# A change to a kernel

A Trainium2 kernel in Tile. Each change is traced through the code before it is run; then its result is given, and at the end why.

## The inputs

From the reference program:

~~~python
D_MODEL = 1024
BATCH = 1
SEQ = 256
DEPTH = 2
N_A_LAYERS = DEPTH // 2
N_B_LAYERS = DEPTH - N_A_LAYERS
N_DENSE = (DEPTH + 1) // 2
N_MOE = DEPTH // 2
CONV_K = 31
N_HEADS = 16
HEAD_DIM = D_MODEL // N_HEADS
MOBA_BLOCK = 256
MOBA_TOPK = 3
Q_CHUNK = 32
D_FF = ((8 * D_MODEL // 3 + 255) // 256) * 256
N_EXPERTS = 8
TOP_K_EXPERTS = 2
D_FF_EXPERT = 7 * D_MODEL // 2
ALPHA = (2.0 * DEPTH) ** 0.25
BETA = (8.0 * DEPTH) ** -0.25
LN_EPS = 1e-5
NEG_INF = -1e30
ADA_INIT = 0.5
kernel_name = "yoco_conformer_moba_deepnorm_moe"
_drawn_inputs = setup_inputs
def setup_inputs(seed: int = 0) -> dict:
    key = jax.random.key(seed)
    ks = jax.random.split(key, 32)
    D = D_MODEL
    def nrm(k, shape, std):
        return jax.random.normal(k, shape, dtype=jnp.float32) * std
    return {
        "x": nrm(ks[0], (BATCH, SEQ, D), 1.0),
        "c": nrm(ks[1], (BATCH, D), 1.0),
        "ada_w": nrm(ks[2], (DEPTH, D, 6 * D), ADA_INIT * D ** -0.5),
        "ada_b": nrm(ks[3], (DEPTH, 6 * D), 0.01),
        "ln_g": 1.0 + nrm(ks[4], (DEPTH, 2, D), 0.05),
        "ln_b": nrm(ks[5], (DEPTH, 2, D), 0.01),
        "conv_in_w": nrm(ks[6], (N_A_LAYERS, D, 2 * D), D ** -0.5),
        "conv_in_b": nrm(ks[7], (N_A_LAYERS, 2 * D), 0.01),
        "conv_dw_w": nrm(ks[8], (N_A_LAYERS, CONV_K, D), CONV_K ** -0.5),
        "conv_dw_b": nrm(ks[9], (N_A_LAYERS, D), 0.01),
        "conv_norm_g": 1.0 + nrm(ks[10], (N_A_LAYERS, D), 0.05),
        "conv_norm_b": nrm(ks[11], (N_A_LAYERS, D), 0.01),
        "conv_out_w": nrm(ks[12], (N_A_LAYERS, D, D), BETA * D ** -0.5),
        "conv_out_b": nrm(ks[13], (N_A_LAYERS, D), 0.01),
        "kv_ada_w": nrm(ks[14], (D, 2 * D), ADA_INIT * D ** -0.5),
        "kv_ada_b": nrm(ks[15], (2 * D,), 0.01),
        "w_kv": nrm(ks[16], (D, 2 * D), D ** -0.5),
        "w_q": nrm(ks[17], (N_B_LAYERS, D, D), D ** -0.5),
        "w_o": nrm(ks[18], (N_B_LAYERS, D, D), BETA * D ** -0.5),
        "ffn_w13": nrm(ks[19], (N_DENSE, D, 2 * D_FF), D ** -0.5),
        "ffn_w2": nrm(ks[20], (N_DENSE, D_FF, D), BETA * D_FF ** -0.5),
        "router_w": nrm(ks[21], (N_MOE, D, N_EXPERTS), D ** -0.5),
        "router_b": nrm(ks[22], (N_MOE, N_EXPERTS), 0.01),
        "moe_w13": nrm(ks[23], (N_MOE, N_EXPERTS, D, 2 * D_FF_EXPERT), D ** -0.5),
        "moe_w2": nrm(ks[24], (N_MOE, N_EXPERTS, D_FF_EXPERT, D), BETA * D_FF_EXPERT ** -0.5),
    }
def setup_inputs(seed=0):
    import zlib
    import numpy as np
    out = dict(_drawn_inputs(seed))
    spreads = {}
    factors = {'ada_b': 3.382,
     'conv_in_b': 5.185,
     'conv_dw_b': 4.795,
     'conv_norm_g': 2.732,
     'conv_norm_b': 20.804,
     'conv_out_b': 3.24,
     'kv_ada_b': 5.922,
     'router_b': 3.058}
    for name, (base, spread) in spreads.items():
        noise = np.random.default_rng([zlib.crc32(name.encode()), seed]).standard_normal(out[name].shape)
        drawn = base * np.exp(spread * noise) if base else spread * noise
        out[name] = jnp.asarray(drawn.astype(out[name].dtype))
    for name, factor in factors.items():
        out[name] = (out[name] * factor).astype(out[name].dtype)
    return out
~~~

## The kernel

This version passes the check below. Parts that the changes do not touch are left out, as marked.

~~~python
import math
from contextlib import ExitStack
import numpy as np
import concourse.bass as bass
import concourse.tile as tile
from concourse import mybir
from concourse.masks import make_identity
from concourse._compat import with_exitstack
F32 = mybir.dt.float32
F32R = mybir.dt.float32r
I32 = mybir.dt.int32
U32 = mybir.dt.uint32
AF = mybir.ActivationFunctionType
ALU = mybir.AluOpType
AX = mybir.AxisListType
P = 128
D = 1024
KB = D // P
S = 256
NT = S // P
CK = 31
H = 16
DH = 64
FF = 2816
NE = 8
FE = 3584
CAP = 128
ALPHA = (2.0 * 2) ** 0.25
EPS = 1e-5
SLOPES = [2.0 ** (-8.0 * (h + 1) / H) for h in range(H)]
MASKED = 2.56e32
_INS = ["x", "c", "ada_w", "ada_b", "ln_g", "ln_b", "conv_in_w", "conv_in_b", "conv_dw_w", "conv_dw_b",
        "conv_norm_g", "conv_norm_b", "conv_out_w", "conv_out_b", "kv_ada_w", "kv_ada_b", "w_kv", "w_q",
        "w_o", "ffn_w13", "ffn_w2", "router_w", "router_b", "moe_w13", "moe_w2"]
CONV_VECTOR = (((0, 0, CK), (2, 0, CK)), ((4, 0, CK), (5, 14, CK), (7, 24, CK)))
LN_ADD = ((1, 1),)
CONV_POOL = ((1, 0, CK), (3, 0, CK), (5, 0, 14))
CONV_TENSOR = ((6, 0, CK), (7, 0, 24))
@with_exitstack
def build(ctx: ExitStack, tc: tile.TileContext, a: dict, dbg: dict | None = None):
    nc = tc.nc
    cpool = ctx.enter_context(tc.tile_pool(name="cpool", bufs=1))
    wraw = ctx.enter_context(tc.tile_pool(name="wraw", bufs=6))
    wsp = ctx.enter_context(tc.tile_pool(name="wsp", bufs=3))
    act = ctx.enter_context(tc.tile_pool(name="act", bufs=1))
    tmp = ctx.enter_context(tc.tile_pool(name="tmp", bufs=2))
    small = ctx.enter_context(tc.tile_pool(name="small", bufs=2))
    psum = ctx.enter_context(tc.tile_pool(name="psum", bufs=4, space=bass.MemoryType.PSUM))
    def dump(name, ap):
        if dbg is not None and name in dbg:
            nc.sync.dma_start(dbg[name], ap)
    def after(*ins):
        stack = ExitStack()
        for i in ins:
            stack.enter_context(tc.issue_after(i.ins))
        return stack
    def mmps(name):
        return psum.tile([P, 512], F32, tag="mm", name=name, bufs=3)
    def accps(name):
        return psum.tile([P, 512], F32, tag="acc", name=name)
    def sideps(name):
        return psum.tile([P, 512], F32, tag="side", name=name, bufs=1)
    crows = small.tile([KB, P], F32, tag="crows", name="crows", bufs=1)
    nc.sync.dma_start(crows[:], a["c"][0].rearrange("(k p) -> k p", p=P))
    dwrows = tmp.tile([124, 2, P], F32, tag="g32", name="dwrows")
    nc.scalar.dma_start(dwrows[:], a["conv_dw_w"][0].rearrange("j (k p) -> (j k) p", p=P)
                        .rearrange("(u r) p -> r u p", u=2))
    ident = cpool.tile([P, P], F32, name="ident")
    make_identity(nc, ident)
    ones = cpool.tile([P, P], F32, name="ones")
    nc.gpsimd.memset(ones[:], 1.0)
    eps = cpool.tile([P, 1], F32, name="eps")
    nc.gpsimd.memset(eps[:], EPS)
    ps = mmps("ps_c")
    nc.tensor.transpose(ps[:, :KB], crows[:], ident[:KB, :KB])
    cact = cpool.tile([P, KB], F32, name="cact")
    nc.scalar.activation(cact[:], ps[:, :KB], AF.Sigmoid)
    nc.vector.tensor_tensor(cact[:], cact[:], ps[:, :KB], op=ALU.mult)
    crep = cpool.tile([P, KB, 32], F32, name="crep")
    nc.vector.tensor_copy(crep[:], cact[:, :, None].to_broadcast([P, KB, 32]))
    rows = tmp.tile([104, P], F32, tag="h32", name="rows")
# ... lines 82 to 88 left out
    dwT = cpool.tile([P, CK * KB], F32, name="dwT")
    ps = mmps("ps_dw")
    for u in range(2):
        nc.tensor.transpose(ps[:, u * 124:(u + 1) * 124], dwrows[:, u, :], ident[:124, :124])
    nc.vector.tensor_copy(dwT[:], ps[:, :248])
    C_IN_B, C_DW_B, C_NG, C_NB, C_LNG, C_LNB = 0, 16, 24, 32, 40, 72
    xtm = act.tile([P, NT, D], F32, tag="xtm", name="xtm")
    def columns():
        cols = cpool.tile([P, 104], F32, name="cols")
        ps = mmps("ps_cols")
        nc.tensor.transpose(ps[:, :104], rows[:], ident[:104, :104])
        nc.vector.tensor_copy(cols[:], ps[:, :104])
        return cols
    spare = {"cout1": ("ab", 2), "cout2": ("ab", 2), "cout3": ("big0", 1), "e2_0_256": ("cd", 4), "eu0_1024_0": ("cd", 4), "eu0_1024_1": ("xtm", 1)}
    def load(src, shape, name, parts=1):
        if name in spare:
            tag, bufs = spare.pop(name)
            t = act.tile([P] + list(shape), F32, tag=tag, name=name, bufs=bufs)
        else:
            t = wraw.tile([P] + list(shape), F32, tag="raw", name=name)
        n = shape[0] // parts
        for i in range(parts):
            last_load[:] = [nc.sync.dma_start(t[:, i * n:(i + 1) * n], src[:, i * n:(i + 1) * n])]
        return t
    last_load = []
    last_split, last_mm, last_norm, last_gt = [], [], [], []
    def split(raw, shape, name, spare=False, parts=1, gates=(), sub=None):
        if spare:
            hi, lo = [act.tile([P] + list(shape), F32R, tag="cd", name=f"{name}_{u}", bufs=4) for u in "hl"]
        else:
            hi = wsp.tile([P] + list(shape), F32R, tag="whi", name=name + "_h")
            lo = wsp.tile([P] + list(shape), F32R, tag="wlo", name=name + "_l")
        n = shape[0] // parts
        for i in range(parts):
            ks = slice(i * n, (i + 1) * n)
            with after(*(gates[i] if gates else ())):
                ia = nc.scalar.activation(hi[:, ks], raw[:, ks], AF.Copy)
                iv = (sub or nc.vector).tensor_tensor(lo[:, ks], raw[:, ks], hi[:, ks].bitcast(F32), op=ALU.subtract)
        last_split[:] = [ia, iv]
        return hi, lo
    def wtile(src, shape, name, spare=False, parts=1, gates=()):
        return split(load(src, shape, name, 1 if gates else parts), shape, name, spare, parts, gates)
    def mm3(out, l, r, start, stop):
        (lh, ll), (rh, rl) = l, r
        nc.tensor.matmul(out, lh, rh, start=start, stop=False)
        nc.tensor.matmul(out, ll, rh, start=False, stop=False)
        return nc.tensor.matmul(out, lh, rl, start=False, stop=stop)
    class Ada:
        def __init__(self, w, b, name):
            self.w, self.b, self.name, self.k, self.raw, self.sum = w, b, name, [0, 0], {}, {}
            self.ps = sideps(name + "_ps")
        def fetch(self, h, n=KB // 2):
            for q in range(self.k[h], min(KB // 2, self.k[h] + n)):
                if (h, q) not in self.raw:
                    self.raw[h, q] = load(self.w[q * 2 * P:(q + 1) * 2 * P, h * D:(h + 1) * D]
                                          .rearrange("(j p) n -> p j n", p=P), [2, D], f"{self.name}_w{h}{q}",
                                              2 if (self.name, h, q) == ("e00", 0, 3) else 1)
        def step(self, h, n=KB // 2):
            self.fetch(h, n)
            for q in range(self.k[h], min(KB // 2, self.k[h] + n)):
                raw = self.raw.pop((h, q))
                for j in range(2):
                    for g in range(4):
                        nc.tensor.matmul(self.ps[32 * g:32 * g + 32, h * 256:(h + 1) * 256], crep[:, 2 * q + j, :],
                                         raw[:, j, g * 256:(g + 1) * 256], start=(q == 0 and j == 0),
                                         stop=(q == KB // 2 - 1 and j == 1))
            self.k[h] = min(KB // 2, self.k[h] + n)
        def vstep(self, h, n=KB // 2):
            self.fetch(h, n)
            for q in range(self.k[h], min(KB // 2, self.k[h] + n)):
                raw = self.raw.pop((h, q))
                for j in range(2):
                    w, c = raw[:, j, :], cact[:, 2 * q + j:2 * q + j + 1]
                    if h not in self.sum:
                        self.sum[h] = tmp.tile([P, D], F32, tag="gm", name=f"{self.name}_s{h}"), q
                        nc.vector.tensor_scalar(self.sum[h][0][:], w, c, None, op0=ALU.mult)
                    else:
                        s = self.sum[h][0]
                        nc.vector.scalar_tensor_tensor(s[:], w, c, s[:], op0=ALU.mult, op1=ALU.add)
            self.k[h] = min(KB // 2, self.k[h] + n)
        def done(self, h):
            self.step(h)
            if h in self.sum:
                s, q = self.sum.pop(h)
                for g in range(4):
                    nc.tensor.matmul(self.ps[32 * g:32 * g + 32, h * 256:(h + 1) * 256], ones[:, :32],
                                     s[:, g * 256:(g + 1) * 256], start=(q == 0), stop=True)
            bias = tmp.tile([P, 256], F32, tag="adab", name=f"{self.name}_b{h}", bufs=2)
            nc.sync.dma_start(bias[:], self.b[h * D:(h + 1) * D].rearrange("(g n) -> g n", g=4)[:, None, :]
                              .to_broadcast([4, 32, 256]))
            e = small.tile([P, 256], F32, tag="adae", name=f"{self.name}_e{h}", bufs=2)
            nc.vector.tensor_tensor(e[:], self.ps[:, h * 256:(h + 1) * 256], bias[:], op=ALU.add)
            return e
    def ada_cols(e, name):
        c = small.tile([P, KB], F32, tag="adac", name=name + "_c", bufs=9)
        ps = mmps(name + "_tr")
        for m in range(2):
            nc.tensor.transpose(ps[:, m * P:(m + 1) * P], e[:, m * P:(m + 1) * P], ident[:])
        nc.vector.tensor_copy(c[:].rearrange("p (g m) -> p g m", g=4),
                              ps[:, :2 * P].rearrange("p (m g r) -> p g m r", m=2, g=4)[:, :, :, 0])
        return c
    def row_parts(e, name, bank=mmps):
        for g in range(4):
            ps = bank(f"{name}_ps{g}")
            gs = slice(32 * g, 32 * g + 1)
            nc.tensor.matmul(ps[:, :256], ones[gs, :], e[gs, :], start=True, stop=True)
            yield slice(g * 256, (g + 1) * 256), ps[:, :256]
    def gate_row(e, name, bank=mmps):
        r = act.tile([P, D], F32, tag="grow", name=name, bufs=1)
        for sl, ps in row_parts(e, name, bank):
            nc.scalar.activation(r[:, sl], ps, AF.Copy, bias=1.0)
        return r
    def row_bcast(src, name, tag="row", bufs=2):
        r = act.tile([P, D], F32, tag=tag, name=name, bufs=bufs)
        nc.sync.dma_start(r[:], src[None, :].to_broadcast([P, D]))
        return r
    def affine(sc, sh, ln, name):
        A = small.tile([P, KB], F32, tag="affA", name=name + "_A", bufs=4)
        B = small.tile([P, KB], F32, tag="affB", name=name + "_B", bufs=4)
        if ln is None:
            nc.vector.tensor_scalar(A[:], sc, 1.0, None, op0=ALU.add)
            nc.vector.tensor_copy(B[:], sh)
        else:
            g = cols[:, C_LNG + 8 * ln:C_LNG + 8 * ln + 8]
            b = cols[:, C_LNB + 8 * ln:C_LNB + 8 * ln + 8]
            nc.vector.scalar_tensor_tensor(A[:], sc, 1.0, g, op0=ALU.add, op1=ALU.mult)
            nc.vector.scalar_tensor_tensor(B[:], sc, 1.0, b, op0=ALU.add, op1=ALU.mult)
            nc.vector.tensor_tensor(B[:], B[:], sh, op=ALU.add)
        return A, B
    def pair8(name, tag, shape=(KB, S)):
        n = {"ab": 2, "cd": 4}[tag]
        return [act.tile([P] + list(shape), F32R, tag=tag, name=f"{name}_{u}", bufs=n) for u in "hl"]
    def to_dmajor(src, name):
        pss = [accps(f"{name}_tr{q}") for q in range(KB // 2)]
        for t in range(NT):
            for q in range(KB // 2):
                for j in range(2):
                    k = 2 * q + j
                    tr = nc.tensor.transpose(pss[q][:, j * S + t * P:j * S + (t + 1) * P],
                                             src[:, t, k * P:(k + 1) * P], ident[:])
        last_mm[:] = [tr]
        return pss
    def modulate(pss, aff, name, tag):
        (A, B), (hh, hl) = aff, pair8(name, tag)
        for q, ps in enumerate(pss):
            h32 = tmp.tile([P, 2, S], F32, tag="h32", name=f"{name}_f{q}")
            ks = slice(2 * q, 2 * q + 2)
            for j in range(2):
                k = 2 * q + j
                la = nc.scalar.activation(h32[:, j, :], ps[:, j * S:(j + 1) * S], AF.Identity,
                                          scale=A[:, k:k + 1], bias=B[:, k:k + 1])
            nc.vector.tensor_copy(hh[:, ks, :], h32[:])
            lv = nc.vector.tensor_tensor(hl[:, ks, :], h32[:], hh[:, ks, :].bitcast(F32), op=ALU.subtract)
        return (hh, hl), (la, lv)
    def rstd_of(var, name, n=1, out=None):
        w = small.tile([P, 3, n], F32, tag=f"lnw{n}", name=name + "_w")
        v, t, r = w[:, 0], w[:, 1], w[:, 2]
        nc.scalar.activation(t, var, AF.Sqrt, bias=eps[:, 0:1])
        nc.vector.tensor_scalar(v, var, EPS, -0.5, op0=ALU.add, op1=ALU.mult)
        nc.vector.reciprocal(r, t)
        if n == 1:
            nc.vector.scalar_tensor_tensor(t, r, v, r, op0=ALU.mult, op1=ALU.mult)
        else:
            nc.vector.tensor_tensor(t, r, r, op=ALU.mult)
            nc.vector.tensor_tensor(t, t, v, op=ALU.mult)
        to = r if out is None else out
        nc.vector.scalar_tensor_tensor(to, t, 1.5, r, op0=ALU.add, op1=ALU.mult)
        return to
    def post_ln(acc, G, XB, name):
        xhat = act.tile([P, NT, D], F32, tag="big0", name=name)
        for t in range(NT):
            st = small.tile([P, 2, 6], F32, tag="bnst", name=f"{name}_st{t}")
            for n in range(2):
                sl = slice(n * 512, (n + 1) * 512)
                nc.vector.tensor_tensor(xhat[:, t, sl], acc[t][n][:], G[:, sl], op=ALU.mult)
                (nc.vector if (t, n) in LN_ADD else nc.gpsimd).tensor_tensor(xhat[:, t, sl], xhat[:, t, sl],
                                                                            XB[:, t, sl], op=ALU.add)
                nc.vector.bn_stats(st[:, n, :], xhat[:, t, sl])
            mv = small.tile([P, 2], F32, tag="bnmv", name=f"{name}_mv{t}")
            nc.vector.bn_aggr(mv[:], st[:])
            r = rstd_of(mv[:, 1:2], f"{name}_{t}")
            h = D if t == NT - 1 else 0
            nmr = small.tile([P, 1], F32, tag="bnnm", name=f"{name}_nm{t}")
            if h < D:
                nc.vector.scalar_tensor_tensor(nmr[:], mv[:, 0:1], -1.0, r, op0=ALU.mult, op1=ALU.mult)
                nc.scalar.activation(xhat[:, t, h:], xhat[:, t, h:], AF.Identity, scale=r, bias=nmr[:])
            if h > 0:
                last_norm[:] = [nc.vector.tensor_scalar(xhat[:, t, :h], xhat[:, t, :h], mv[:, 0:1], r,
                                                        op0=ALU.subtract, op1=ALU.mult)]
        return xhat
    def ln_rows(ln):
        l, i = divmod(ln, 2)
        return row_bcast(a["ln_g"][l, i], f"lng{ln}"), row_bcast(a["ln_b"][l, i], f"lnb{ln}")
    def next_xb(xhat, rows, name):
        xb = act.tile([P, NT, D], F32, tag="xtm", name=name)
# ... lines 284 to 289 left out
        for t in range(NT):
            for n in range(2):
                ns = slice(n * 512, (n + 1) * 512)
                nc.vector.scalar_tensor_tensor(xb[:, t, ns], b[:, ns], ALPHA, xb[:, t, ns], op0=ALU.mult, op1=ALU.add)
        return xb
    def rows_tm(acc, tiles, nrows):
        for t in range(NT):
            ts = slice(t * P, (t + 1) * P)
            for n in range(2):
                cs = slice(n * 512, (n + 1) * 512)
                for r0, (gh, gl, b0), (wh, wl) in tiles:
                    for j in range(2):
                        last_mm[:] = [mm3(acc[t][n][:], (gh[:, b0 + j, ts], gl[:, b0 + j, ts]), (wh[:, j, cs], wl[:, j, cs]),
                            r0 + j * P == 0, r0 + j * P == nrows - P)]
    def row_tile(w, r0, name, spare=False):
        return wtile(w[r0:r0 + 2 * P, :].rearrange("(k p) n -> p k n", p=P), [2, D], f"{name}{r0}", spare)
    def proj_tm(hT, w, name, behind=()):
        acc = [[accps(f"{name}_a{t}{n}") for n in range(2)] for t in range(NT)]
        tiles = [(q * 2 * P, (hT[0], hT[1], 2 * q), w[q] if isinstance(w, list) else row_tile(w, q * 2 * P, name))
                 for q in range(KB // 2)]
        for i, part in enumerate((tiles[:1], tiles[1:2], tiles[2:])):
            with after(*behind[i:i + 1]):
                rows_tm(acc, part, D)
        return acc
    def coltile(w, c0, width, q, name, parts=1, gates=()):
        if f"{name}_{q}" in early:
            return early.pop(f"{name}_{q}")
        n = 2048 // width
        return wtile(w[q * n * P:(q + 1) * n * P, c0:c0 + width].rearrange("(k p) n -> p k n", p=P), [n, width],
                     f"{name}_{q}", parts=parts, gates=gates)
    early = {}
    def colchunk(w, c0, width, name, lead=(), parts=1):
        return list(lead) + [coltile(w, c0, width, q, name, parts) for q in range(len(lead), KB * width // 2048)]
    def dmajor(ps, tiles, hT):
        k0 = 0
        for wh, wl in tiles:
            n = wh.shape[1]
            for f in range(2 * len(ps)):
                out = ps[f // 2][:, f % 2 * S:(f % 2 + 1) * S]
                fs = slice(f * P, (f + 1) * P)
                for k in range(n):
                    mm3(out, (wh[:, k, fs], wl[:, k, fs]), (hT[0][:, k0 + k, :], hT[1][:, k0 + k, :]),
                        k0 + k == 0 and f % 2 == 0, k0 + k == KB - 1 and f % 2 == 1)
            k0 += n
    aw, ab = a["ada_w"], a["ada_b"]
    def ada_group(l, g, name):
        return Ada(aw[l, :, g * 2048:(g + 1) * 2048], ab[l, g * 2048:(g + 1) * 2048], name)
    dgs = {}
    def tap_w(i, j):
        return dwT[:, j * KB + i:j * KB + i + 1]
    def conv_diag(i, u):
        dgs[i, u] = act.tile([P, 16, P], F32, tag="cd", name=f"dg{i}_{u}", bufs=4)
        for j in range(16 * u, min(dict((b, e) for b, _, e in CONV_TENSOR)[i], 16 * u + 16)):
            nc.scalar.activation(dgs[i, u][:, j % 16, :], ident[:], AF.Copy, scale=tap_w(i, j))
    for i, u in ((CONV_TENSOR[0][0], 0), (CONV_TENSOR[0][0], 1), (CONV_TENSOR[1][0], 0)):
        conv_diag(i, u)
    e00 = ada_group(0, 0, "e00")
    e00.step(1)
    e00.step(0, 1)
    nc.sync.dma_start(xtm[:], a["x"][0].rearrange("(t p) d -> p t d", p=P))
    cols = columns()
    xps = to_dmajor(xtm, "x")
    c00c = ada_cols(e00.done(1), "c00c")
    c00h = ada_cols(e00.done(0), "c00h")
    A, B = affine(c00c[:], c00h[:], None, "aff0")
    hT, behind = modulate(xps, (A, B), "h0", "ab")
    U = act.tile([P, KB, S + CK - 1], F32, tag="big0", name="U")
    nc.gpsimd.memset(U[:, :, 0:CK - 1], 0.0)
    dw = act.tile([P, KB, S], F32, tag="cd", name="dw", bufs=4)
    win = a["conv_in_w"][0]
    def conv_vector(grp):
        dst, ps = {}, [accps(f"cvv{i}") for i, _, _ in grp]
        for u, (i, j0, j1) in enumerate(grp):
            dst[i] = dw[:, i, :] if j0 == 0 else tmp.tile([P, S], F32, tag="g32", name=f"cp{i}")[:]
        for j in range(CK):
            for u, (i, j0, j1) in enumerate(grp):
                part = ps[u][:, :S]
                if j == j0:
                    nc.vector.tensor_scalar(part, U[:, i, j:j + S], tap_w(i, j),
                                            cols[:, C_DW_B + i:C_DW_B + i + 1] if j == 0 else None, op0=ALU.mult,
                                            **({"op1": ALU.add} if j == 0 else {}))
                elif j0 < j < j1:
                    nc.vector.scalar_tensor_tensor(part if j < j1 - 1 else dst[i], U[:, i, j:j + S], tap_w(i, j), part,
                                                   op0=ALU.mult, op1=ALU.add)
        return dst
    conv_last, conv_evac = [], []
    def conv_pool(i, j0, j1):
        nc.scalar.activation(dw[:, i, :], U[:, i, j0:j0 + S], AF.Identity, scale=tap_w(i, j0),
                             bias=cols[:, C_DW_B + i:C_DW_B + i + 1])
        for b0 in range(j0 + 1, j1, 4):
            pr = tmp.tile([P, 4, S], F32, tag="gm", name=f"pr{i}_{b0}")
            for j in range(b0, min(j1, b0 + 4)):
                ia = nc.scalar.activation(pr[:, j - b0, :], U[:, i, j:j + S], AF.Copy, scale=tap_w(i, j))
                iv = nc.gpsimd.tensor_tensor(dw[:, i, :], dw[:, i, :], pr[:, j - b0, :], op=ALU.add)
                conv_last[:] = [ia, iv]
    def conv_tensor(i, j0, j1):
        ps = mmps(f"cv{i}")
        for j in range(j0, j1):
            nc.tensor.matmul(ps[:, :S], dgs[i, j // 16][:, j % 16, :], U[:, i, j:j + S], start=(j == j0),
                             stop=(j == j1 - 1))
        conv_evac[:] = [nc.scalar.activation(dw[:, i, :], ps[:, :S], AF.Identity, bias=cols[:, C_DW_B + i:C_DW_B + i + 1])]
    for ch in range(4):
        with after(*(() if ch == 0 else behind)):
            wg = colchunk(win, D + ch * 256, 256, f"cig{ch}", parts=1 if ch else 2)
        ps = mmps(f"cgp{ch}")
        sg = tmp.tile([P, 2, S], F32, tag="h32", name=f"sg{ch}")
        dmajor([ps], wg, hT)
        for j in range(2):
            i = ch * 2 + j
            nc.scalar.activation(sg[:, j, :], ps[:, j * S:(j + 1) * S], AF.Sigmoid,
                                 bias=cols[:, C_IN_B + 8 + i:C_IN_B + 9 + i])
        with after(*behind):
            wa = colchunk(win, ch * 256, 256, f"cia{ch}")
        ps = mmps(f"cap{ch}")
        dmajor([ps], wa, hT)
        for j in range(2):
            i = ch * 2 + j
            nc.vector.scalar_tensor_tensor(U[:, i, CK - 1:], ps[:, j * S:(j + 1) * S],
                                           cols[:, C_IN_B + i:C_IN_B + i + 1], sg[:, j, :],
                                           op0=ALU.add, op1=ALU.mult)
    for i, j0, j1 in CONV_POOL:
        conv_pool(i, j0, j1)
    parts = {}
    for grp in CONV_VECTOR:
        parts.update(conv_vector(grp))
    with after(*last_load):
        bout = row_bcast(a["conv_out_b"][0], "bout")
        lnr = ln_rows(0)
    e01 = ada_group(0, 1, "e01")
    e01.step(0)
    e01.step(1, 2)
    conv_tensor(*CONV_TENSOR[0])
    conv_diag(CONV_TENSOR[1][0], 1)
    conv_tensor(*CONV_TENSOR[1])
    e01_0 = e01.done(0)
    for i, j0, j1 in (p for grp in CONV_VECTOR for p in grp):
        if j0:
            conv_last.append(nc.vector.tensor_tensor(dw[:, i, :], dw[:, i, :], parts[i], op=ALU.add))
    dump("U", U[:, :, CK - 1:])
    dump("dw", dw[:])
    wout = []
    for q in range(KB // 2):
        raw = load(a["conv_out_w"][0][q * 2 * P:(q + 1) * 2 * P, :].rearrange("(k p) n -> p k n", p=P), [2, D], f"cout{q}")
        with after(*conv_last, *(conv_evac if q else ())):
            wout.append(split(raw, [2, D], f"cout{q}", q == 3, sub=nc.gpsimd))
    bst = small.tile([P, NT, KB // 2, 6], F32, tag="cnst", name="cn_st", bufs=1)
    for i, k0 in enumerate((0, 2, 4, 6)):
        ps = mmps(f"cn_tr{k0}")
        for t in range(NT):
            for j in range(2):
                tr = nc.tensor.transpose(ps[:, t * S + j * P:t * S + (j + 1) * P], dw[:, k0 + j, t * P:(t + 1) * P], ident[:])
        for t in range(NT):
            nc.vector.bn_stats(bst[:, t, i, :], ps[:, t * S:(t + 1) * S])
    mv = small.tile([P, NT, 2], F32, tag="cnmv", name="cn_mv", bufs=1)
    for t in range(NT):
        nc.vector.bn_aggr(mv[:, t, :], bst[:, t])
    rn = small.tile([P, 2, NT], F32, tag="cnrn", name="cn_rn", bufs=1)
    rc = rstd_of(mv[:, :, 1], "cn", n=NT)
    dgm = tmp.tile([P, 2 * NT, P], F32, tag="g32", name="cn_dg")
# ... lines 449 to 453 left out
    e02 = ada_group(0, 2, "e02")
    with after(tr):
        e01.step(1)
        e01_1 = e01.done(1)
        e02.step(0, 2)
    e02.fetch(0)
    psr = accps("cn_rows")
    for u in range(2):
        rows = nc.tensor.matmul(psr[:, u * S:(u + 1) * S], ones[:],
                                dgm[:, u * NT:(u + 1) * NT, :].rearrange("p t c -> p (t c)"), start=True, stop=True)
    with after(rows):
        e02.step(0)
        G01 = gate_row(e01_0, "G01")
        c01h = ada_cols(e01_1, "c01h")
        e02.fetch(1)
    zh, zl = pair8("z", "ab")
    for q in range(KB // 2):
        ks = slice(2 * q, 2 * q + 2)
        for u, op in enumerate((ALU.mult, ALU.add)):
            nc.vector.tensor_tensor(dw[:, ks, :], dw[:, ks, :],
                                    psr[:, None, u * S:(u + 1) * S].to_broadcast([P, 2, S]), op=op)
        z32 = tmp.tile([P, 2, S], F32, tag="h32", name=f"z{q}")
        for j in range(2):
            k = 2 * q + j
            nc.scalar.activation(z32[:, j, :], dw[:, k, :], AF.Silu, scale=cols[:, C_NG + k:C_NG + k + 1],
                                 bias=cols[:, C_NB + k:C_NB + k + 1])
        nc.scalar.activation(zh[:, ks, :], z32[:], AF.Copy)
        lz = nc.vector.tensor_tensor(zl[:, ks, :], z32[:], zh[:, ks, :].bitcast(F32), op=ALU.subtract)
    with after(lz):
        nc.vector.tensor_tensor(bout[:], bout[:], G01[:], op=ALU.mult)
        for t in range(NT):
            nc.vector.scalar_tensor_tensor(xtm[:, t, :], xtm[:, t, :], ALPHA, bout[:], op0=ALU.mult, op1=ALU.add)
    acc = proj_tm((zh, zl), wout, "cout")
    w13, w2 = a["ffn_w13"][0], a["ffn_w2"][0]
    lead = [coltile(w13, 0, 512, 0, "fa0")]
    with after(lz):
        c02c = ada_cols(e02.done(0), "c02c")
    with after(*last_mm):
        e02.step(1)
        G02e = e02.done(1)
    ekv = Ada(a["kv_ada_w"], a["kv_ada_b"], "ekv")
    ekv.fetch(0, 3)
    xh0 = post_ln(acc, G01, xtm, "xh0")
    dump("xh0", xh0[:])
    pss = to_dmajor(xh0, "x1")
    with after(*last_mm):
        ekv.step(0, 3)
    hT, last = modulate(pss, affine(c02c[:], c01h[:], 0, "aff1"), "h1", "ab")
    acc = [[accps(f"ff_a{t}{n}") for n in range(2)] for t in range(NT)]
    def ffn_up(c0, width, lead=()):
        nb = width // P
        gt = act.tile([P, 2, nb, S], F32R, tag="cd", name=f"gt{c0}", bufs=4)
        gh, gl = gt[:, 0], gt[:, 1]
        ss = []
        wa = colchunk(w13, c0, width, f"fa{c0}", lead)
        pss = [mmps(f"fap{c0}_{q}") for q in range(nb // 2)]
        dmajor(pss, wa, hT)
        for q, ps in enumerate(pss):
            ss.append(tmp.tile([P, 512], F32, tag="h32", name=f"s{c0}_{q}"))
            nc.scalar.activation(ss[q][:], ps[:], AF.Silu)
        wb = colchunk(w13, FF + c0, width, f"fb{c0}")
        pss = [mmps(f"fbp{c0}_{q}") for q in range(nb // 2)]
        dmajor(pss, wb, hT)
        for q, ps in enumerate(pss):
            g = tmp.tile([P, 512], F32, tag="g32", name=f"g{c0}_{q}")
            nc.vector.tensor_tensor(g[:], ss[q][:], ps[:], op=ALU.mult)
            ghq = gh[:, 2 * q:2 * q + 2, :].rearrange("p k s -> p (k s)")
            nc.scalar.activation(ghq, g[:], AF.Copy)
            nc.vector.tensor_tensor(gl[:, 2 * q:2 * q + 2, :].rearrange("p k s -> p (k s)"), g[:],
                                    ghq.bitcast(F32), op=ALU.subtract)
        return [(c0 + 2 * q * P, (gh, gl, 2 * q)) for q in range(nb // 2)]
    def ffn_down(parts):
        rows_tm(acc, [(r0, b0, row_tile(w2, r0, "f2_")) for r0, b0 in parts], FF)
    pend = []
    for i, c0 in enumerate(range(0, FF, 512)):
        if i == 0:
            with after(last[1]):
                nxt = ffn_up(c0, 512, lead)
        else:
            nxt = ffn_up(c0, min(512, FF - c0))
        if i == 1:
            with after(*last_mm):
                G02 = gate_row(G02e, "G02")
            with after(last_split[1]):
                xb = next_xb(xh0, lnr, "xb1")
        if i == 1:
# ... lines 540 to 559 left out
    e11.fetch(1)
    with after(*last_mm):
        e11.step(0)
    xh1 = post_ln(acc, G02, xb, "xh1")
# ... lines 564 to 572 left out
    qT = act.tile([P, KB, S], F32, tag="big0", name="qT")
    kT = act.tile([P, KB, S], F32, tag="cd", name="kT", bufs=4)
    V = act.tile([P, NT, D], F32, tag="cd", name="V", bufs=4)
    for ch in range(2):
        for w, hh, dst, sc in ((wq, hq, qT, DH ** -0.5), (wkv, hkv, kT, 1.0)):
# ... lines 578 to 591 left out
    SP = [(0, P), (P, P + S)]
    dist = act.tile([P, P + S], F32, tag="dist", name="dist")
# ... lines 594 to 599 left out
    def scores(hb, bank):
        sc = act.tile([P, 2, P + S], F32, tag="cd", name=f"sc{hb}", bufs=4)
        mx = small.tile([P, NT, 2], F32, tag="mx", name=f"mx{hb}")
        sm = small.tile([P, NT, 2], F32, tag="sm", name=f"sm{hb}")
# ... lines 604 to 631 left out
    for hb in range(KB):
        sc = scs.pop(hb)
        pso = mmps(f"pso{hb}")
        PT = tmp.tile([P, 2, S + P], F32, tag="gm", name=f"PT{hb}")
# ... lines 636 to 653 left out
    sel = cpool.tile([P, NE], F32, name="sel")
# ... lines 655 to 657 left out
    rw = act.tile([P, KB, 32], F32, tag="dist", name="rw")
    nc.gpsimd.memset(rw[:], 0.0)
    nc.sync.dma_start(rw[:, :, :NE], a["router_w"][0].rearrange("(k p) e -> p k e", p=P))
    rb = act.tile([P, NE], F32, tag="rb", name="rb")
    nc.sync.dma_start(rb[:], a["router_b"][0][None, :].to_broadcast([P, NE]))
    ioe = small.tile([P, CAP], F32, tag="ioe", name="ioe", bufs=1)
    nc.gpsimd.iota(ioe[:], pattern=[[1, CAP]], base=0, channel_multiplier=0, allow_small_or_imprecise_dtypes=True)
    tri = cpool.tile([P, P], F32, name="tri")
# ... lines 666 to 672 left out
    A, B = affine(c12c[:], c11h[:], 2, "aff3")
    psl = mmps("logits")
    for q, ps in enumerate(pss):
        h32 = tmp.tile([P, 2, S], F32, tag="h32", name=f"r_f{q}")
# ... lines 677 to 687 left out
    lgT = tmp.tile([P, S], F32, tag="g32", name="lgT")
# ... lines 689 to 697 left out
    lg = small.tile([P, NT, NE], F32, tag="lg", name="lg", bufs=1)
# ... lines 699 to 701 left out
    top = small.tile([P, NT, 8], F32, tag="top", name="top", bufs=1)
    tix = small.tile([P, NT, 8], U32, tag="tix", name="tix", bufs=1)
# ... lines 704 to 706 left out
    tif = small.tile([P, NT, 2], F32, tag="tif", name="tif", bufs=1)
    nc.vector.tensor_copy(tif[:], tix[:, :, 0:2])
    pick = small.tile([P, NT, 2, NE], F32, tag="pick", name="pick", bufs=1)
    nc.vector.tensor_tensor(pick[:], ioe[:, None, None, :NE].to_broadcast([P, NT, 2, NE]),
                            tif[:, :, :, None].to_broadcast([P, NT, 2, NE]), op=ALU.is_equal)
    M = small.tile([P, NT, NE], F32, tag="M", name="M", bufs=1)
# ... lines 713 to 717 left out
    m1 = small.tile([P, NT, NE], F32, tag="m1", name="m1", bufs=1)
    nc.vector.tensor_scalar(m1[:], M[:], -4096.0, 4096.0, op0=ALU.mult, op1=ALU.add)
    pos = small.tile([P, NT, NE], F32, tag="pos", name="pos", bufs=1)
    last_pos = nc.vector.tensor_tensor(pos[:], m1[:], psp[:, 0:2 * NE].rearrange("p (t e) -> p t e", t=NT), op=ALU.add)
    pos2 = small.tile([P, NT, NE], F32, tag="pos2", name="pos2", bufs=1)
    gates = small.tile([P, NT, NE], F32, tag="gates", name="gates", bufs=1)
    cmi = small.tile([P, 1], I32, tag="cmi", name="cmi", bufs=1)
    w01 = small.tile([P, 2, NT], F32, tag="w01", name="w01", bufs=1)
    nc.vector.tensor_tensor(w01[:, 1, :], top[:, :, 1], top[:, :, 0], op=ALU.subtract)
    nc.scalar.activation(w01[:, 1, :], w01[:, 1, :], AF.Exp)
    def route_rest():
# ... lines 729 to 739 left out
        cmax = small.tile([P, 1], F32, tag="cmax", name="cmax", bufs=1)
# ... lines 741 to 744 left out
    for nm in ("ln_g", "ln_b"):
        fine.append(tmp.tile([P, 256], F32, tag="adab", name=f"fin_{nm}", bufs=2))
        nc.sync.dma_start(fine[-1][0:P:32, :], a[nm][1, 1].rearrange("(g n) -> g n", g=4))
    class Gather:
        def __init__(self, e0, n, posx, name):
            self.n, self.name = n, name
            self.oneh = tmp.tile([P, NT, n, CAP], F32R, tag="oneh", name=name + "_P", bufs=1)
            for t in range(NT):
                for i in range(n):
                    self.last = nc.vector.tensor_scalar(self.oneh[:, t, i, :], ioe[:], posx[:, t, e0 + i:e0 + i + 1],
                                                        None, op0=ALU.is_equal)
            self.xe = [act.tile([P, 2, KB, CAP], F32R, tag="cd", name=f"{name}_x{i}", bufs=4) for i in range(n)]
            self.pt = [act.tile([P, S], F32R, tag="pt", name=f"{name}_pt{i}", bufs=4) for i in range(n)]
        def block(self, k, bank=mmps):
# ... lines 759 to 765 left out
            x32 = tmp.tile([P, n, CAP], F32, tag="h32", name=f"{self.name}_f{k}")
# ... lines 767 to 773 left out
        def transposes(self):
            for i in range(self.n):
                ps = sideps(f"{self.name}_pt{i}")
                for t in range(NT):
                    nc.tensor.transpose(ps[:, t * P:(t + 1) * P], self.oneh[:, t, i, :].bitcast(F32), ident[:])
                nc.scalar.activation(self.pt[i][:], ps[:, :S], AF.Copy)
        def result(self):
            return [(x[:, 0], x[:, 1], p) for x, p in zip(self.xe, self.pt)]
    def exp_up(e, j, xe, lead=()):
        w = a["moe_w13"][0, e]
        ps = []
# ... lines 785 to 793 left out
        s = tmp.tile([P, 512], F32, tag="h32", name=f"es{e}_{j}")
        g = tmp.tile([P, 512], F32, tag="g32", name=f"eg{e}_{j}")
# ... lines 796 to 800 left out
        gt = tmp.tile([P, 2, 4, CAP], F32R, tag="gm", name=f"egt{e}_{j}")
# ... lines 802 to 808 left out
    def exp_down(e, j, gh, gl):
# ... lines 810 to 813 left out
        if e == NE - 1 and j == FE // 512 - 1:
            for n in range(2):
# ... lines 816 to 818 left out
                raw = wraw.tile([P, 4, 512], F32, tag="raw", name=name)
                hi = wsp.tile([P, 4, 512], F32R, tag="whi", name=name + "_h")
                lo = wsp.tile([P, 4, 512], F32R, tag="wlo", name=name + "_l")
# ... lines 822 to 841 left out
    def weigh(e):
        o = oacc.pop(e)
        om = act.tile([P, 2, 2, 512], F32R, tag="big0", name=f"om{e}")
        for n in range(2):
            ns = slice(n * 512, (n + 1) * 512)
            og = tmp.tile([P, 512], F32, tag="g32", name=f"og{e}_{n}")
            nc.vector.tensor_tensor(og[:], o[n][:], G12[:, ns], op=ALU.mult)
            nc.scalar.activation(om[:, n, 0, :], og[:], AF.Copy)
            nc.vector.tensor_tensor(om[:, n, 1, :], og[:], om[:, n, 0, :].bitcast(F32), op=ALU.subtract)
        return om
    def combine(e, om, pt, n):
        ns = slice(n * 512, (n + 1) * 512)
        for t in range(NT):
            ps = mmps(f"cb{e}_{n}{t}")
            nc.tensor.matmul(ps[:], pt[:, t * P:(t + 1) * P], om[:, n, 0, :], start=True, stop=False)
            nc.tensor.matmul(ps[:], pt[:, t * P:(t + 1) * P], om[:, n, 1, :], start=False, stop=True)
            onto(e, ps, t, ns)
    def onto(e, ps, t, ns):
        nc.vector.scalar_tensor_tensor(xb[:, t, ns], ps[:], gates[:, t, e:e + 1], xb[:, t, ns], op0=ALU.mult,
                                       op1=ALU.add)
    def finish(e, pt):
        o = oacc.pop(e)
        for n in range(2):
            ns = slice(n * 512, (n + 1) * 512)
            og = tmp.tile([P, 512], F32, tag="g32", name=f"og{e}_{n}")
            nc.vector.tensor_tensor(og[:], o[n][:], G12[:, ns], op=ALU.mult)
            for t in range(NT):
                ps = mmps(f"cb{e}_{n}{t}")
                nc.tensor.matmul(ps[:], pt[:, t * P:(t + 1) * P].bitcast(F32), og[:], start=True, stop=True)
                onto(e, ps, t, ns)
# ... lines 872 to 919 left out
    def fin_rows():
        for u, e in enumerate(fine):
            r = act.tile([P, D], F32, tag="row", name=f"fin{u}", bufs=2)
            for sl, ps in row_parts(e, f"fin{u}"):
                nc.scalar.activation(r[:, sl], ps, AF.Copy)
            fin.append(r)
    G12 = None
    def gate2():
        nonlocal G12
        G12 = gate_row(e12_1, "G12")
    def resid():
        nonlocal xb
        xb = next_xb(xh2, lnr, "xb3")
    experts(pos, "g", lead, {(0, 1): route_rest, (0, 4): gate2, (0, 5): resid}, fin_rows)
    g, b = fin
    mvf = small.tile([P, NT, 2], F32, tag="mvf", name="mvf", bufs=1)
    rf = small.tile([P, NT], F32, tag="rf", name="rf", bufs=1)
    xo = act.tile([P, NT, D], F32, tag="big0", name="xo")
    def final_norm(name):
        for t in range(NT):
            st = small.tile([P, 2, 6], F32, tag="bnst", name=f"{name}_st{t}")
            for n in range(2):
                nc.vector.bn_stats(st[:, n, :], xb[:, t, n * 512:(n + 1) * 512])
            nc.vector.bn_aggr(mvf[:, t, :], st[:])
        rstd_of(mvf[:, :, 1], name, NT, rf[:])
        for t in range(NT):
            for n in range(2):
                ns = slice(n * 512, (n + 1) * 512)
                nc.vector.scalar_tensor_tensor(xo[:, t, ns], xb[:, t, ns], mvf[:, t, 0:1], g[:, ns], op0=ALU.subtract,
                                               op1=ALU.mult)
# ... lines 950 to 960 left out
def kernel(**inputs):
# ... lines 962 to 968 left out
    for name in _INS:
        v = _np.ascontiguousarray(inputs[name])
        arrays[f"in_{name}_dram"] = v
        args[name] = nc.dram_tensor(f"in_{name}_dram", v.shape, _mybir.dt.from_np(v.dtype), kind="ExternalInput").ap()
    args["out"] = nc.dram_tensor("out_0_dram", (1, S, D), F32, kind="ExternalOutput").ap()
# ... lines 974 to 978 left out
~~~

## The check

Each version is built for the chip and then run in the instruction-level simulator with its race detector on. The run must end, and the outputs must be finite and agree with the reference within bounds. A version can fail by a data race, a semaphore race, a deadlock, NaN or inf, wrong values, a read of memory that it has not written, or a refusal by the build. The simulator fills memory that was never written with NaN and refuses most reads of bytes that still belong to an earlier tile. Tile gives a tile its slot at its first write; tiles of one tag take their slots in the order in which the code first writes them, while other ready work may be reordered; a deadlock over slots is found when the kernel is built.

## Change 1, to the kernel above

~~~diff
--- before.py
+++ after.py
@@ -33,6 +33,7 @@
         "conv_norm_g", "conv_norm_b", "conv_out_w", "conv_out_b", "kv_ada_w", "kv_ada_b", "w_kv", "w_q",
         "w_o", "ffn_w13", "ffn_w2", "router_w", "router_b", "moe_w13", "moe_w2"]
 CONV_VECTOR = (((0, 0, CK), (2, 0, CK)), ((4, 0, CK), (5, 14, CK), (7, 24, CK)))
+FIRST = 3
 LN_ADD = ((1, 1),)
 CONV_POOL = ((1, 0, CK), (3, 0, CK), (5, 0, 14))
 CONV_TENSOR = ((6, 0, CK), (7, 0, 24))
@@ -142,7 +143,7 @@
                 if (h, q) not in self.raw:
                     self.raw[h, q] = load(self.w[q * 2 * P:(q + 1) * 2 * P, h * D:(h + 1) * D]
                                           .rearrange("(j p) n -> p j n", p=P), [2, D], f"{self.name}_w{h}{q}",
-                                              2 if (self.name, h, q) == ("e00", 0, 3) else 1)
+                                              2 if (self.name, q) == ("e00", 3) else 1)
         def step(self, h, n=KB // 2):
             self.fetch(h, n)
             for q in range(self.k[h], min(KB // 2, self.k[h] + n)):
@@ -235,8 +236,8 @@
             ks = slice(2 * q, 2 * q + 2)
             for j in range(2):
                 k = 2 * q + j
-                la = nc.scalar.activation(h32[:, j, :], ps[:, j * S:(j + 1) * S], AF.Identity,
-                                          scale=A[:, k:k + 1], bias=B[:, k:k + 1])
+                la = nc.scalar.activation(h32[:, j, :], ps[:, j * S:(j + 1) * S], AF.Copy if B is None else AF.Identity,
+                                          scale=A[:, k:k + 1], **({} if B is None else {"bias": B[:, k:k + 1]}))
             nc.vector.tensor_copy(hh[:, ks, :], h32[:])
             lv = nc.vector.tensor_tensor(hl[:, ks, :], h32[:], hh[:, ks, :].bitcast(F32), op=ALU.subtract)
         return (hh, hl), (la, lv)
@@ -341,22 +342,48 @@
         dgs[i, u] = act.tile([P, 16, P], F32, tag="cd", name=f"dg{i}_{u}", bufs=4)
         for j in range(16 * u, min(dict((b, e) for b, _, e in CONV_TENSOR)[i], 16 * u + 16)):
             nc.scalar.activation(dgs[i, u][:, j % 16, :], ident[:], AF.Copy, scale=tap_w(i, j))
-    for i, u in ((CONV_TENSOR[0][0], 0), (CONV_TENSOR[0][0], 1), (CONV_TENSOR[1][0], 0)):
-        conv_diag(i, u)
+    win = a["conv_in_w"][0]
+    def in_cols(t):
+        return (D if t % 2 == 0 else 0) + t // 2 * 256
     e00 = ada_group(0, 0, "e00")
+    e00.step(1, 3)
+    nc.sync.dma_start(xtm[:], a["x"][0].rearrange("(t p) d -> p t d", p=P))
     e00.step(1)
-    e00.step(0, 1)
-    nc.sync.dma_start(xtm[:], a["x"][0].rearrange("(t p) d -> p t d", p=P))
     cols = columns()
     xps = to_dmajor(xtm, "x")
     c00c = ada_cols(e00.done(1), "c00c")
+    A = small.tile([P, KB], F32, tag="affA", name="aff0_A", bufs=4)
+    nc.vector.tensor_scalar(A[:], c00c[:], 1.0, None, op0=ALU.add)
+    hs, _ = modulate(xps, (A, None), "hs0", "cd")
+    wfirst, psfirst = [], []
+    for t in range(FIRST):
+        wfirst += colchunk(win, in_cols(t), 256, f"ci{t}", parts=1 if t else 2)
+        psfirst.append(mmps(f"cip{t}"))
+        dmajor([psfirst[-1]], wfirst[-1:], hs)
+    for i, u in ((CONV_TENSOR[0][0], 0), (CONV_TENSOR[0][0], 1), (CONV_TENSOR[1][0], 0)):
+        conv_diag(i, u)
     c00h = ada_cols(e00.done(0), "c00h")
-    A, B = affine(c00c[:], c00h[:], None, "aff0")
-    hT, behind = modulate(xps, (A, B), "h0", "ab")
+    hT, behind = modulate(xps, (A, c00h), "h0", "ab")
+    shp = small.tile([P, KB, 2], F32R, tag="shp", name="shp", bufs=1)
+    nc.vector.tensor_copy(shp[:, :, 0], c00h[:])
+    nc.vector.tensor_tensor(shp[:, :, 1], c00h[:], shp[:, :, 0].bitcast(F32), op=ALU.subtract)
+    pssh = sideps("shw")
+    for t, (wh, wl) in enumerate(wfirst):
+        for f in range(2):
+            c = (2 * t + f) * 2
+            for k in range(KB):
+                for u, w in enumerate((wh, wl)):
+                    nc.tensor.matmul(pssh[:, c:c + 2], w[:, k, f * P:(f + 1) * P], shp[:, k, :],
+                                     start=(t == f == k == u == 0),
+                                     stop=(t == FIRST - 1 and f == 1 and k == KB - 1 and u == 1))
+    cin = small.tile([P, FIRST, 2], F32, tag="cin", name="cin", bufs=1)
+    nc.vector.tensor_reduce(cin[:], pssh[:, :FIRST * 4].rearrange("p (t f u) -> p t f u", f=2, u=2), axis=AX.X, op=ALU.add)
+    for t in range(FIRST):
+        b0 = C_IN_B + in_cols(t) // P
+        nc.vector.tensor_tensor(cin[:, t, :], cin[:, t, :], cols[:, b0:b0 + 2], op=ALU.add)
     U = act.tile([P, KB, S + CK - 1], F32, tag="big0", name="U")
     nc.gpsimd.memset(U[:, :, 0:CK - 1], 0.0)
     dw = act.tile([P, KB, S], F32, tag="cd", name="dw", bufs=4)
-    win = a["conv_in_w"][0]
     def conv_vector(grp):
         dst, ps = {}, [accps(f"cvv{i}") for i, _, _ in grp]
         for u, (i, j0, j1) in enumerate(grp):
@@ -388,24 +415,23 @@
             nc.tensor.matmul(ps[:, :S], dgs[i, j // 16][:, j % 16, :], U[:, i, j:j + S], start=(j == j0),
                              stop=(j == j1 - 1))
         conv_evac[:] = [nc.scalar.activation(dw[:, i, :], ps[:, :S], AF.Identity, bias=cols[:, C_DW_B + i:C_DW_B + i + 1])]
+    def in_tile(t):
+        b0 = C_IN_B + in_cols(t) // P
+        if t < FIRST:
+            return psfirst[t], [cin[:, t, f:f + 1] for f in range(2)]
+        with after(*behind):
+            w = colchunk(win, in_cols(t), 256, f"ci{t}")
+        ps = mmps(f"cip{t}")
+        dmajor([ps], w, hT)
+        return ps, [cols[:, b0 + f:b0 + f + 1] for f in range(2)]
     for ch in range(4):
-        with after(*(() if ch == 0 else behind)):
-            wg = colchunk(win, D + ch * 256, 256, f"cig{ch}", parts=1 if ch else 2)
-        ps = mmps(f"cgp{ch}")
+        ps, bias = in_tile(2 * ch)
         sg = tmp.tile([P, 2, S], F32, tag="h32", name=f"sg{ch}")
-        dmajor([ps], wg, hT)
         for j in range(2):
-            i = ch * 2 + j
-            nc.scalar.activation(sg[:, j, :], ps[:, j * S:(j + 1) * S], AF.Sigmoid,
-                                 bias=cols[:, C_IN_B + 8 + i:C_IN_B + 9 + i])
-        with after(*behind):
-            wa = colchunk(win, ch * 256, 256, f"cia{ch}")
-        ps = mmps(f"cap{ch}")
-        dmajor([ps], wa, hT)
+            nc.scalar.activation(sg[:, j, :], ps[:, j * S:(j + 1) * S], AF.Sigmoid, bias=bias[j])
+        ps, bias = in_tile(2 * ch + 1)
         for j in range(2):
-            i = ch * 2 + j
-            nc.vector.scalar_tensor_tensor(U[:, i, CK - 1:], ps[:, j * S:(j + 1) * S],
-                                           cols[:, C_IN_B + i:C_IN_B + i + 1], sg[:, j, :],
+            nc.vector.scalar_tensor_tensor(U[:, ch * 2 + j, CK - 1:], ps[:, j * S:(j + 1) * S], bias[j], sg[:, j, :],
                                            op0=ALU.add, op1=ALU.mult)
     for i, j0, j1 in CONV_POOL:
         conv_pool(i, j0, j1)
~~~

### Trace

1. The hunks in order.
   - A constant `FIRST = 3`.
   - `Ada.fetch`: the two-part load now covers `e00` q=3 for both h.
   - `modulate`: `B is None` selects `AF.Copy` with a scale and no bias.
   - The start is reordered: `e00.step(1, 3)`, x load, `e00.step(1)`, then an unshifted `hs0` pair in tag "cd". Three column tiles `ci0..ci2` follow (tags "raw", "whi", "wlo"), with three "mm" banks `cip0..cip2`. The diagonals come next ("cd"), then `c00h`, then `h0` in "ab".
   - A shift product goes into side bank `shw` through `shp`, giving `cin`.
   - `in_tile` replaces the loop's projections; `psfirst` is read there for t < 3.

2. `fetch` and `step`. `step(1, 3)` runs q=0,1,2 and sets `k[1]=3`; `step(1)` then runs q=3; `done(1)` finds nothing left. Half h=1 stops at q=3, j=1, before `done(0)` issues h=0's first `start=True`. Would that start, which clears bits across the bank, damage h=1? No partial sum of h=1 is open by then, and data is not cleared. In `load`, parts=2 gives n=1 and slices 0:1 and 1:2, covering all of [2, D]. This is sound.

3. `modulate` with `B=None`. `AF.Copy` with a per-partition scale AP is the form `conv_diag` uses. For the second call, `(A, c00h)`, `B[:, k:k+1]` slices a [P, 8] tile. A is `1 + c00c`, as `affine` computed, and B was a plain copy of `sh`. The values are the same. Both calls read the four "acc" banks `xps`, and `cvv*` takes those banks only after the second call's reads.

4. Tag "cd", 4 slots. First writes in order: hs0_h, hs0_l, dg6_0, dg6_1, dg7_0, dw. The fifth needs hs0_h's slot, whose last reader is the `dmajor` for t=2. Does that matmul depend on any diagonal? It needs `hs`, `ci2` and a bank, so dg7_0 gets its slot afterwards, and dw follows into hs0_l's. No cycle here.

5. Tags "whi"/"wlo", 3 slots each. One colchunk of width 256 makes KB*256/2048 = 1 tile, so `ci0`, `ci1`, `ci2` fill all three until the `pssh` matmuls read them. The fourth, `ci3`, is first written in `in_tile(3)`, after those matmuls in code. Nothing before the `pssh` matmuls writes either tag. Within this tag alone the wait is satisfiable. The raw tiles are freed by `split`, so `e00`'s h=0 loads can proceed.

6. The algebra. `hs = x*A`, and the missing term is W^T c00h. `pssh` columns c = 4t+2f, width 2, hold W times the hi and lo parts of c00h, for w hi and w lo. Summing u gives the shift term. Largest end column: t=2, f=1 gives 10..11, and the reduce reads `:12`. One start is issued at t=f=k=u=0; later columns find cleared bits and overwrite first, then accumulate. `in_cols(0)=1024` gives b0 = 8, `in_cols(1)=0` gives b0 = 0, and `in_cols(2)=1280` gives b0 = 10, matching the old bias indices. The values would be right.

7. Side bank, 1 slot: `e00_ps`, then `shw`, then `e01_ps`. `shw` waits for the read in `done(0)`, which precedes it. No conflict.

8. New operands. `shp` is F32R, written hi by a copy and lo by a subtract over both halves before the matmuls. `cin` is written by the reduce before the adds. `tensor_reduce` reads one PSUM operand and writes SBUF. Sizes are 64 and 24 bytes per partition. Nothing here is unwritten or large.

9. Tag "mm": `psum.tile(..., tag="mm", name=name, bufs=3)`. First writes in code order are ps_c, ps_dw, ps_cols, c00c_tr, cip0, cip1, cip2. Then comes `c00h = ada_cols(e00.done(0), "c00h")`, whose body has `ps = mmps(name + "_tr")` and a transpose into it. Numbering slots by turn: ps_c 0, ps_dw 1, ps_cols 2, c00c_tr 0, cip0 1, cip1 2, cip2 0. The eighth tile, c00h_tr, needs one of the three banks now held by cip0, cip1 and cip2. Is any of them free by then?

10. Readers of `psfirst`. The only ones are in the `ch` loop. For ch=0, `in_tile(0)` feeds the `Sigmoid` reading `ps` with `bias=cin[:, 0, f:f+1]`, and `in_tile(1)` feeds the `scalar_tensor_tensor` with `cin[:, 1, f:f+1]`. For ch=1, `in_tile(2)` feeds the Sigmoid with `cin[:, 2, ...]`. So all three banks are released only after `cin` exists.

11. What `cin` needs. `cin` is reduced from `pssh`, whose matmuls read `shp`. `shp` is copied from `c00h[:]`, and `c00h` is a copy out of c00h_tr. c00h_tr needs an "mm" bank held by cip0..cip2, which closes the ring: c00h_tr → bank of a cip tile → Sigmoid or U write → cin → pssh → shp → c00h → c00h_tr.

12. Could reordering break it? First writes within one tag follow code order, and `dmajor([psfirst[-1]], ...)` for t=0,1,2 precedes the transpose of `ada_cols`. The scheduler therefore cannot give c00h_tr its bank before cip2. `ada_cols` takes no other bank: `mmps` is fixed in its body. The "acc" and "side" tags have their own slots, 4 and 1, which with 3 make all 8 banks of PSUM, so none is spare. Nothing in the left-out lines 82 to 88 can release a cip bank. With `FIRST = 2` the ring would not form; with 3 it does.

13. Remaining places. `in_tile(3)` onward uses `hT` and `behind`, defined before use. `win` is now defined earlier. The U write's index `ch * 2 + j` equals the old i. These are moot given step 12.

14. Weighing. Steps 2 to 8 leave no fault of values, space or operands. Steps 9 to 12 give a cycle over the three "mm" slots that exists on every schedule. It is met when slots are assigned at build time, before any simulation. The forecast is a deadlock over PSUM slots.

Verdict before the run: it deadlocks (chance of passing: 2 in 100).

### Result

The version deadlocked.

~~~text
DeadlockException: Deadlock detected!
Tile rw_4848 (needed by I-4849, InstMemset from kernel.py::685) is waiting for a slot of tag 'dist' of pool 'act' (bufs=1); all of that tag's slots are held by dist_4224.
Tile cout3_1354 (needed by I-1355, InstDMACopy from kernel.py::112) is waiting for a slot of tag 'big0' of pool 'act' (bufs=1); all of that tag's slots are held by U_604.
Tile lnb0_1199 (needed by I-1200, InstDMACopy from kernel.py::204) is waiting for a slot of tag 'row' of pool 'act' (bufs=2); all of that tag's slots are held by bout_1195, lng0_1197.
Tile c00h_tr_473 (needed by I-474, InstMatmult from kernel.py::187) is waiting for a slot of tag 'mm' of pool 'psum' (bufs=3); all of that tag's slots are held by cip0_218, cip1_273, cip2_328.
Tile e01_w01_1204 (needed by I-1205, InstDMACopy from kernel.py::112) is waiting for a slot of tag 'raw' of pool 'wraw' (bufs=6); all of that tag's slots are held by ci3_0_615, ci4_0_672, ci5_0_730, ci6_0_787, ci7_0_845, e01_w00_1202.
Tile e02_b0_1639 (needed by I-1640, InstDMACopy from kernel.py::178) is waiting for a slot of tag 'adab' of pool 'tmp' (bufs=2); all of that tag's slots are held by e01_b0_1330, e01_b1_1427.
If the tiles on a line above must be live at the same time, raise bufs= for their tag or give some of them another tag.
  line 1000, in kernel: with _tile.TileContext(nc, schedule_with_timeline_sim=True) as tc:
~~~

## Trying a fix

Steps 9 to 12 found it: c00h_tr_473 waits for an "mm" slot while cip0_218, cip1_273 and cip2_328 hold all three pending `cin`. The repair needs a bank outside that ring; "side" is free once `done(0)` has read `e00_ps`, and `FIRST = 3` stays.

~~~diff
--- before.py
+++ after.py
@@ -181,7 +181,7 @@
             nc.vector.tensor_tensor(e[:], self.ps[:, h * 256:(h + 1) * 256], bias[:], op=ALU.add)
             return e
-    def ada_cols(e, name):
+    def ada_cols(e, name, bank=mmps):
         c = small.tile([P, KB], F32, tag="adac", name=name + "_c", bufs=9)
-        ps = mmps(name + "_tr")
+        ps = bank(name + "_tr")
         for m in range(2):
             nc.tensor.transpose(ps[:, m * P:(m + 1) * P], e[:, m * P:(m + 1) * P], ident[:])
@@ -363,5 +363,5 @@
     for i, u in ((CONV_TENSOR[0][0], 0), (CONV_TENSOR[0][0], 1), (CONV_TENSOR[1][0], 0)):
         conv_diag(i, u)
-    c00h = ada_cols(e00.done(0), "c00h")
+    c00h = ada_cols(e00.done(0), "c00h", sideps)
     hT, behind = modulate(xps, (A, c00h), "h0", "ab")
     shp = small.tile([P, KB, 2], F32R, tag="shp", name="shp", bufs=1)
~~~

The side bank's first writes become `e00_ps`, `c00h_tr`, `shw`, `e01_ps`. Each tile's last read precedes the next tile's write and needs no later side tile, so the ring opens and all eight PSUM banks stay as counted. The "cd", "raw" and split tags also drain in order. What remains is a fault hidden by the build failure, such as a refusal of the two-column `shp` matmuls or a value out of bounds; steps 6 and 8 make that unlikely. Chance of passing: 88 in 100.

The patched version passed the check.

The run confirms that the build now places every slot and that the values, the shift product in `shw` included, stay within bounds; the patched version was not run on a chip. The patch cures the fault. It keeps `FIRST = 3` and gives up no overlap that the data allowed: `c00h_tr` already needed the read of `e00_ps`, and `shw` already needed `c00h`. Another place to mend is `FIRST`: by step 12, 2 opens the ring, at the price of one early column tile; no run shown tested that.

## Why change 1 failed

The rule is the stated slot rule: tiles of one tag are first written in code order, and a slot returns only after its tile's readers. A ring over the slots of one tag therefore holds on every schedule.

Before the change, `c00h_tr` came ahead of every projection tile, and the readers of those tiles took their bias straight from `cols`, so no projection bank, once written, waited for `c00h`.

On a chip. The build stops while the instructions are being ordered, so no program exists and nothing reaches a chip.

The trace in hindsight. The deciding steps are 9 to 12, and they hold. Recounted: 3 + 4 + 1 = 8 banks; `in_cols(2)` = 1280 gives b0 = 10; the last shift columns are 10 and 11; `shp` is 64 bytes and `cin` 24. The slot turns in step 9 could shift if lines 82 to 88 take an "mm" tile, but the ring does not depend on them. The first run settled the order doubt of step 12. It stopped at the build, so it left the values of step 6 and the tags of steps 4, 5 and 7 open; the run of the patched version passed with all of them in place, with the side bank of step 7 now carrying `c00h_tr` between `e00_ps` and `shw`.

To carry over. When a change keeps results in the slots of a tag, such as PSUM banks, until a later correction is ready, count the slots of that tag still held and check that every tile on the path to the correction, including those inside helpers such as `ada_cols`, can still get one.
